# Transformer trunk: sink attention, gated FFN, pooling mix, routed mixture of experts

A Trainium2 kernel in raw Bass, and a series of changes to it. Each change is traced through the code, then its result is given.

The kernel runs each engine as its own program inside one block, ordered only by explicit semaphore waits. After attention, the dense FFN and the pooling mix, PE walks eight experts: it gathers tokens through banks 6 and 7 into `xg`, forms gate and up products in banks 0 to 3, transposes the hidden tiles, runs the down product in `bank[2]` and scatters the result back to `xres`. Each expert serves 64 base rows, and 32 extension rows under `ext > 0`, whose products use `bank[4]`, `bank[5]` and `bank[3]`. SP streams twelve weight chunks per expert through six `ring` slots and reloads a slot once both the base and the extension counters say it was read. If `over` is set, further rounds run in a loop up to `NIT`; otherwise `final(NE)` closes the expert part.

## The inputs

The reference program's inputs, by name, type and shape:

~~~text
x: float32 [1, 256, 1024]
attn_norm: float32 [1, 1024]
attn_w_qkv: float32 [1, 1024, 1536]
attn_sinks: float32 [1, 16]
attn_w_o: float32 [1, 1024, 1024]
ffn_norm: float32 [1, 1024]
ffn_w_gate: float32 [1, 1024, 2816]
ffn_w_up: float32 [1, 1024, 2816]
ffn_w_down: float32 [1, 2816, 1024]
pool_norm: float32 [1, 1024]
pool_w: float32 [1, 4, 256, 256]
pool_scale: float32 [1, 1024]
moe_norm: float32 [1, 1024]
moe_w_router: float32 [1, 1024, 8]
moe_w_gate: float32 [1, 8, 1024, 3584]
moe_w_up: float32 [1, 8, 1024, 3584]
moe_w_down: float32 [1, 8, 3584, 1024]
final_norm: float32 [1024]
~~~

## The kernel

This version passes the check below. Parts that the changes do not touch are left out, as marked.

~~~python
from contextlib import ExitStack
import concourse.bass as bass
from concourse import mybir
F32 = mybir.dt.float32
I32 = mybir.dt.int32
U32 = mybir.dt.uint32
ALU = mybir.AluOpType
ACT = mybir.ActivationFunctionType
AX_X = mybir.AxisListType.X
P = 128
BANK = 512
D, S, T = 1024, 256, 2
KD = D // P
HD, NH, NKV = 64, 16, 4
QW, KVW = NH * HD, NKV * HD
F0 = 2816
NE, FE = 8, 3584
EPS = 1e-5
WINDOWS = (2, 4, 8, 16)
FAR = 2.56e32
SLOTS = 6
LEAD_SLOTS = 4
SLOT = 7168
FFN_TILES = (6, 6, 5, 5)
NFT = sum(FFN_TILES)
FH = FE // 2
FJ = FH // 4
NI = FH // P
ID = NI // 2
BASE, EXT = 64, 32
CAP = BASE + EXT
ROUNDS = -(-S // CAP)
NIT = ROUNDS * NE
C_QKV, C_WO, C_FFN = 0, 3, 5
C_POOL = C_FFN + 12
C_MOE = C_POOL + 1
PER_IT = 12
MOE_SLOT = (4, 5, 2, 3, 0, 1)
assert NFT * P == F0 and PER_IT % SLOTS == 0 and ID * D == SLOT and KD * 2 * FJ == SLOT
UNITS = ((0, 0), (0, 1), (1, 0), (1, 1))
HTR_BANK = (0, 1, 4, 5)
def batches_of(u):
    sizes = [2 * (n + 1) for _, n in UNITS]
    first = sum(sizes[:u])
    pairs = [(b, kt) for b in range(2) for kt in ((1,) if UNITS[u][1] == 0 else (0, 1))]
    return [(first + i, b, kt) for i, (b, kt) in enumerate(pairs)]
class Steps:
    def __init__(self, eng, sem):
        self.eng, self.sem, self.n, self.loop = eng, sem, 0, 0
    def step(self, ins):
        ins.then_inc(self.sem, 1)
        self.n += 1
    def wait(self):
        self.eng.wait_ge(self.sem, self.n + self.loop)
    def link(self, ins):
        self.step(ins)
        self.wait()
def trunk_kernel(nc, x, norm_gains, attn_w_qkv, attn_sinks, attn_w_o, ffn_w_gate, ffn_w_up,
                 ffn_w_down, pool_w, pool_scale, moe_w_router, moe_w_gate,
                 moe_w_up, moe_w_down, final_norm, out):
    with ExitStack() as ctx:
        def sb(name, shape, dt=F32):
            return ctx.enter_context(nc.sbuf_tensor(name, shape, dt))
        def sem(name):
            return ctx.enter_context(nc.semaphore(name))
        bank = [ctx.enter_context(nc.psum_tensor(f"bank{i}", [P, BANK], F32)) for i in range(8)]
# ... lines 67 to 141 left out
        OVER, COL = NIT + 2, NIT + 3
# ... lines 143 to 230 left out
        def out_rows(t):
            return ring[5][:, t * D:t * D + D]
        def cols(i, a, w):
            return ring[i][:, 0:a * w].rearrange("p (a w) -> p a w", a=a)
        def piece(w, at, a, n):
            return w[at:at + P * a * n].rearrange("(p a n) -> p a n", p=P, a=a)
# ... lines 237 to 261 left out
        assert len(read_by) == C_MOE
        def moe_slot(c):
            return MOE_SLOT[c % SLOTS]
        def moe_full(it, c):
            return landed[moe_slot(c)] + 32 * it + 16 * (c // SLOTS + 1)
        block = ctx.enter_context(nc.Block())
        @block.sync
        def _(sp):
# ... lines 270 to 277 left out
            def load_chunk(it, e, c):
                s = moe_slot(c)
                if c < 8:
                    w = (moe_w_up if c % 2 else moe_w_gate)[bass.ds(e, 1), c // 2]
                else:
                    w = moe_w_down[bass.ds(e, 1), c - 8]
                sp.dma_start(ring[s][:, :], w.rearrange("o p n -> (o p) n")).then_inc(full[s], 16)
            for n, (dst, src) in list(enumerate(stream))[1:]:
                if n == 2:
# ... lines 287 to 299 left out
            def load_expert(it, e, first=False):
                for c in range(2 if first else 0, PER_IT):
                    if c >= SLOTS:
                        b = c - SLOTS
                        sp.wait_ge(up_done if b % 2 else gate_done, 4 * it + b // 2 + 1)
                        sp.wait_ge(upx_done if b % 2 else gatex_done, 4 * it + b // 2 + 1)
                    elif first:
                        sp.wait_ge(*read_by[C_MOE - SLOTS + c])
                    elif c < 2:
                        sp.wait_ge(up_done if c else gate_done, 4 * it)
                        sp.wait_ge(upx_done if c else gatex_done, 4 * it)
                    else:
                        sp.wait_ge(down_done, 4 * it + c - 5)
                        sp.wait_ge(downx_done, 4 * it + c - 5)
                    load_chunk(it, e, c)
            load_expert(0, 0, first=True)
# ... lines 316 to 319 left out
            with sp.If(over > 0):
# ... lines 321 to 324 left out
                sp.wait_ge(gate_done, 4 * NIT)
                sp.wait_ge(gatex_done, 4 * NIT)
            with sp.Else():
                sp.wait_ge(gate_done, 4 * NE)
                sp.wait_ge(gatex_done, 4 * NE)
            sp.dma_start(final_b, final_norm.rearrange("(a d) -> a d", a=1).broadcast_to([P, D])).then_inc(final_in, 16)
            for t in range(T):
# ... lines 332 to 338 left out
            def select(t, pattern, base, mult, op, fill):
                own.link(nc.gpsimd.affine_select(out=t, in_=t, compare_op=op, fill=fill, base=base,
                                                 pattern=pattern, channel_multiplier=mult))
# ... lines 342 to 378 left out
        def _(act):
            own = Steps(act, act_step)
            def preload(func):
                own.wait()
                own.step(nc.scalar.activation(warm[:, :], eps_t[:, :], func))
            act.wait_ge(ident_ready, 1)
            own.step(nc.scalar.activation(warm[:, :], eps_t[:, :], ACT.Sqrt))
            def norm(q, t):
                if q == 0:
                    act.wait_ge(x_in[t], 16)
                else:
                    act.wait_ge(x_ready, T * (q - 1) + t + 1)
                own.link(nc.scalar.activation(nrm[:, t, :], xres[:, t, :], ACT.Square,
                                              accum_out=ssq[:, t:t + 1]))
                nc.scalar.activation(std[:, t:t + 1], ssq[:, t:t + 1], ACT.Sqrt, bias=eps_t[:, 0:1],
                                     scale=1.0 / D).then_inc(std_ready, 1)
            for t in range(T):
                norm(0, t)
            def queries(m):
                for i in (2 * m, 2 * m + 1):
                    act.wait_ge(qkv_done, i + 3)
                    nc.scalar.activation(qT[:, 2 * i:2 * i + 2, :],
                                         bank[4 + i][:, :].rearrange("p (a s) -> p a s", a=2),
                                         ACT.Copy, scale=HD ** -0.5).then_inc(q_ready, 1)
            queries(0)
            preload(ACT.Exp)
            def exps(u, n):
                act.wait_ge(negm_ready, u + 1)
                w0 = P if n == 0 else 0
                for h in range(8):
                    pr = prob[u % 2][:, h // 4, h % 4, w0:]
                    own.step(nc.scalar.activation(pr, pr, ACT.Exp, bias=negm[:, u % 2, h:h + 1],
                                                  accum_out=rsum[:, u % 2, h:h + 1]))
                nc.scalar.activation(esink[:, u % 2, :], esink[:, u % 2, :], ACT.Exp).then_inc(exp_done, 1)
            def keep_pT(u):
                if u >= 1:
                    act.wait_ge(pv_done, u)
                for bt, b, kt in batches_of(u):
                    act.wait_ge(pt_done, bt + 1)
                    nc.scalar.activation(pT[:, b, kt, :, :],
                                         bank[4 + bt % 2][:, :].rearrange("p (i q) -> p i q", i=4),
                                         ACT.Copy).then_inc(pt_ready, 1)
            def keep_o(u, m, n):
                act.wait_ge(pv_done, u + 1)
                nc.scalar.activation(oT[:, 4 * m:4 * m + 4, n * P:n * P + P],
                                     bank[6 + u % 2][:, :].rearrange("p (i q) -> p i q", i=4),
                                     ACT.Copy).then_inc(o_ready, 1)
# ... lines 426 to 457 left out
            def flag(at):
                one = flags[0:1, at:at + 1] if isinstance(at, int) else flags[0:1, bass.ds(at, 1)]
                return act.value_load(one, min_val=0, max_val=1)
            def expert(it):
                ext = flag(it + 1)
                for j in range(4):
# ... lines 464 to 468 left out
                    with act.If(ext > 0):
                        act.wait_ge(gatex_done, 4 * it + j + 1)
                        if j >= 1:
                            act.wait_ge(hidx_ready, 4 * it + j)
                        nc.scalar.activation(silx[0:64, :], bank[4][64:128, 0:FJ],
                                             ACT.Copy).then_inc(oddg_ready, 1)
                        act.wait_ge(gatex_ready, 4 * it + j + 1)
                        nc.scalar.activation(silx[0:64, :], silx[0:64, :],
                                             ACT.Silu).then_inc(silx_ready, 1)
                        act.wait_ge(upx_done, 4 * it + j + 1)
                        nc.scalar.activation(hidx[0:64, j * FJ:j * FJ + FJ], bank[5][64:128, 0:FJ],
                                             ACT.Copy).then_inc(oddu_ready, 1)
# ... lines 481 to 484 left out
                for b in (0, 2):
                    act.wait_ge(htr_done, 4 * it + b + 1)
                    i, n = 4 * b, min(4, NI - 4 * b)
                    nc.scalar.activation(hg[:, i:i + n, :],
                                         bank[HTR_BANK[b]][:, 0:n * P].rearrange("p (i s) -> p i s", i=n),
                                         ACT.Copy).then_inc(hgA_ready, 1)
                with act.If(ext > 0):
                    act.wait_ge(hxtr_done, 2 * it + 1)
# ... lines 493 to 495 left out
                with act.Else():
                    act.sem_inc(hgxA_ready, 1)
                act.wait_ge(ctr_done, it + 2)
                nc.scalar.activation(sc[:, :, :], bank[4][:, :].rearrange("p (a q) -> p a q", a=4),
                                     ACT.Copy).then_inc(sc_ready, 1)
                act.wait_ge(down_done, 4 * it + 4)
                nc.scalar.activation(y[0:64, 0, :], bank[2][0:64, :], ACT.Copy).then_inc(y_ready, 1)
# ... lines 503 to 517 left out
        def _(dve):
            own = Steps(dve, dve_step)
            def norm(q, t):
                dve.wait_ge(std_ready, T * q + t + 1)
                own.link(nc.vector.reciprocal(rstd[:, t:t + 1], std[:, t:t + 1]))
                nc.vector.tensor_scalar(nrm[:, t, :], xres[:, t, :], rstd[:, t:t + 1], None,
                                        ALU.mult).then_inc(nrm_ready, 1)
            def gained(dst, src, gi, n):
                g = gains[:, gi:gi + n].rearrange("p (k o) -> p k o", o=1)
                return nc.vector.tensor_tensor(dst, src, g.broadcast_to([P, n, dst.shape[2]]), ALU.mult)
            def keep_hT(t, gi, banks, first, to=hT):
                for kh in range(2):
                    n = 2 * t + kh
                    dve.wait_ge(tr_done, first + n + 1)
                    gained(to[:, 4 * kh:4 * kh + 4, t * P:t * P + P],
                           bank[banks + n][:, :].rearrange("p (k s) -> p k s", k=4),
                           gi + 4 * kh, 4).then_inc(hT_ready, 1)
            def add_x(t, banks, wait, value):
                dve.wait_ge(wait, value)
                for h in range(2):
                    xs = xres[:, t, h * BANK:h * BANK + BANK]
                    ins = nc.vector.tensor_tensor(xs, bank[banks + 2 * t + h][:, :], xs, ALU.add)
                    if h == 0:
                        own.step(ins)
                    else:
                        own.wait()
                        ins.then_inc(x_ready, 1)
# ... lines 545 to 586 left out
            def normalise(u, n):
                w0 = P if n == 0 else 0
                dve.wait_ge(exp_done, u + 1)
                rd = rden[:, u % 2, :]
                own.link(nc.vector.tensor_tensor(rd, rsum[:, u % 2, :], esink[:, u % 2, :], ALU.add))
                own.link(nc.vector.reciprocal(rd, rd))
                pr = prob[u % 2][:, :, :, w0:].rearrange("p b i k -> p (b i) k")
                r = rd.rearrange("p (h o) -> p h o", o=1).broadcast_to([P, 8, 2 * P - w0])
                nc.vector.tensor_tensor(pr, pr, r, ALU.mult).then_inc(prob_ready, 1)
# ... lines 596 to 615 left out
            def keep_poolT(t):
                for kh in range(2):
                    dve.wait_ge(pooled, 2 * t + kh + 1)
                    gained(poolT[:, 4 * kh:4 * kh + 4, t * P:t * P + P],
                           bank[2 * t + kh][:, :].rearrange("p (k s) -> p k s", k=4),
                           2 * KD + 4 * kh, 4).then_inc(poolT_ready, 1)
# ... lines 622 to 627 left out
            def add_mix(t, h):
                dve.wait_ge(mix_done if h else mixh_done, t + 1)
                xs = xres[:, t, h * BANK:h * BANK + BANK]
                if h:
                    dve.wait_ge(xh_ready, t + 1)
                nc.vector.tensor_tensor(xs, bank[4 + 2 * t + h][:, :], xs,
                                        ALU.add).then_inc(x_ready if h else xh_ready, 1)
# ... lines 635 to 658 left out
            def flag(at, top=1):
                one = flags[0:1, at:at + 1] if isinstance(at, int) else flags[0:1, bass.ds(at, 1)]
                return dve.value_load(one, min_val=0, max_val=top)
            def column(it):
                return flag(it + COL, NIT)
            def dispatch(col, side):
                for t in range(T):
                    nc.vector.tensor_scalar(disp[:, t, side * CAP:side * CAP + CAP], iota_f[:, 0:CAP],
                                            slot[:, t, bass.ds(col, 1)], None,
                                            ALU.is_equal).then_inc((disp_part, disp_ready)[t], 1)
            def keep_xg(e, side):
                for h in range(2):
                    dve.wait_ge(gather_done, 2 * e + h + 1)
                    gained(xg[:, 4 * h:4 * h + 4, side * CAP:side * CAP + CAP],
                           bank[6 + h][:, 0:4 * CAP].rearrange("p (k s) -> p k s", k=4),
                           3 * KD + 4 * h, 4).then_inc(xg_ready, 1)
            def keep_pair(e, half):
                for b in range(2):
                    k = 4 * half + 2 * b
                    dve.wait_ge(gather_done, 2 * e + 2 * half + b + 1)
                    gained(xg[:, k:k + 2, :], bank[6 + b][:, 0:4 * CAP].rearrange("p (k s) -> p k s", k=2),
                           3 * KD + k, 2).then_inc(xg_ready, 1)
            def scattered(n, t, banks=6):
                for h in range(2):
                    dve.wait_ge(scat_done, 2 * (n * T + t) + h + 1)
                    hs = slice(h * BANK, h * BANK + BANK)
                    nc.vector.tensor_tensor(xres[:, t, hs], bank[banks + h][:, :], xres[:, t, hs],
                                            ALU.add).then_inc(xadd_done, 1)
# ... lines 687 to 697 left out
            def turns(v):
                return v.rearrange("p (n b) -> p b n", b=2)
# ... lines 700 to 727 left out
            dve.wait_ge(zeros_ready, 1)
            def expert(it, looped=False):
                ext = flag(it + 1)
                dve.wait_ge(ctr_done, it + 1)
                col = column(it)
                dve.wait_ge(xadd_done, 4 * it + 4)
                for t in range(T):
                    nc.vector.tensor_scalar(dispw[:, t, :], slot_id[:, :], slot[:, t, bass.ds(col, 1)],
                                            comb[:, t, bass.ds(col, 1)], ALU.is_equal,
                                            ALU.mult).then_inc(dispw_ready, 1)
                for j in range(4):
                    js = slice(j * FJ, j * FJ + FJ)
# ... lines 740 to 743 left out
                    with dve.If(ext > 0):
                        dve.wait_ge(oddg_ready, 4 * it + j + 1)
                        nc.vector.tensor_tensor(silx[0:64, :], bank[4][0:64, 0:FJ], silx[0:64, :],
                                                ALU.add).then_inc(gatex_ready, 1)
                        dve.wait_ge(oddu_ready, 4 * it + j + 1)
                        nc.vector.tensor_tensor(hidx[0:64, js], bank[5][0:64, 0:FJ], hidx[0:64, js],
                                                ALU.add).then_inc(upx_ready, 1)
                        dve.wait_ge(silx_ready, 4 * it + j + 1)
                        dve.wait_ge(upx_ready, 4 * it + j + 1)
                        nc.vector.tensor_tensor(hidx[0:64, js], hidx[0:64, js], silx[0:64, :],
                                                ALU.mult).then_inc(hidx_ready, 1)
# ... lines 755 to 775 left out
                for b in (1, 3):
# ... lines 777 to 780 left out
                    nc.vector.tensor_copy(hg[:, i:i + n, :],
                                          bank[HTR_BANK[b]][:, 0:n * P].rearrange("p (i s) -> p i s", i=n)
                                          ).then_inc(hgV_ready, 1)
                with dve.If(ext > 0):
                    dve.wait_ge(hxtr_done, 2 * it + 2)
# ... lines 786 to 792 left out
                with dve.If(ext > 0):
                    dve.wait_ge(downx_done, 4 * it + 4)
                    for h in range(2):
                        hp = slice(64 - 64 * h, 128 - 64 * h)
# ... lines 797 to 799 left out
            def final(n, t):
                if t == 0:
                    dve.wait_ge(xadd_done, 4 * n + 4)
                scattered(n, t, (6, 0)[t])
                dve.wait_ge(xadd_done, 4 * n + 2 * t + 6)
                dve.sem_inc(x_ready, 1)
# ... lines 806 to 834 left out
        def _(pe):
            mm = nc.tensor.matmul
            def chunk_landed(n):
                pe.wait_ge(full[ready_at[n][0]], ready_at[n][1])
            def transposes(q, banks, ts=range(T)):
                for t in ts:
                    pe.wait_ge(nrm_ready, T * q + t + 1)
                    for kh in range(2):
                        for k in range(4):
                            c = (4 * kh + k) * P
                            last = nc.tensor.transpose(bank[banks + 2 * t + kh][:, k * P:k * P + P],
                                                       nrm[:, t, c:c + P], ident[:, :])
                        last.then_inc(tr_done, 1)
# ... lines 848 to 852 left out
            def values_of(t, ks):
                for k in ks:
                    last = mm(bank[7][:, t * KVW:t * KVW + KVW], hT[:, k, t * P:t * P + P],
                              w[:, k, KVW:2 * KVW], start=k == 0, stop=k == KD - 1)
                return last
# ... lines 858 to 863 left out
            for m in range(2):
                for k in range(KD):
                    last = mm(bank[0][:, m * S:m * S + S], w[:, k, m * P:m * P + P], hT[:, k, :],
                              start=k == 0, stop=k == KD - 1)
            last.then_inc(qkv_done, 1)
            values_of(1, range(KD)).then_inc(qkv_done, 1)
            def queries(m, pairs=range(4)):
                chunk_landed(C_QKV + 1 + m)
                w = stream[C_QKV + 1 + m][0]
                for i in pairs:
                    for k in range(KD):
                        for b in range(2):
                            c = (4 * b + i) * HD
                            last = mm(bank[4 + 2 * m + i // 2][64 * b:64 * b + 64, (i % 2) * S:(i % 2) * S + S],
                                      w[:, k, c:c + HD], hT[:, k, :], start=k == 0, stop=k == KD - 1)
                    if i % 2:
                        last.then_inc(qkv_done, 1)
            def scores(u, m, n):
# ... lines 882 to 887 left out
                for i in range(4):
                    for b in range(2):
                        last = mm(bank[2 * b + i // 2][:, (i % 2) * 2 * P + w0:(i % 2 + 1) * 2 * P],
                                  qT[64 * b:64 * b + 64, 4 * m + i, n * P:n * P + P],
                                  kT[64 * b:64 * b + 64, m, 0:2 * P - w0], start=True, stop=True)
                last.then_inc(s_done, 1)
            def keys_down(u):
                pe.wait_ge(prob_ready, u + 1)
                for bt, b, kt in batches_of(u):
                    if bt >= 2:
                        pe.wait_ge(pt_ready, bt - 1)
                    else:
                        pe.wait_ge(q_ready, 2)
                    for i in range(4):
                        last = nc.tensor.transpose(bank[4 + bt % 2][:, i * P:i * P + P],
                                                   prob[u % 2][:, b, i, kt * P:kt * P + P], ident[:, :])
                    last.then_inc(pt_done, 1)
            def values(u, m, n):
# ... lines 906 to 911 left out
                for kt in kts:
                    for b in range(2):
                        g = 2 * m + b
                        last = mm(bank[6 + u % 2][64 * b:64 * b + 64, :],
                                  vv[:, n - 1 + kt, g * HD:g * HD + HD],
                                  pT[:, b, kt, :, :].rearrange("p i q -> p (i q)"),
                                  start=kt == kts[0], stop=kt == 1)
                last.then_inc(pv_done, 1)
            def project(m, t, tiles_of_block=range(4)):
                pe.wait_ge(o_ready, 2 * m + 2)
                chunk_landed(C_WO + m)
                w = cols((C_WO + m) % LEAD_SLOTS, 4, D)
                for i in tiles_of_block:
                    for h in range(2):
                        last = mm(bank[2 * t + h][:, :], oT[:, 4 * m + i, t * P:t * P + P],
                                  w[:, i, h * BANK:h * BANK + BANK], start=m == 0 and i == 0,
                                  stop=m == 1 and i == 3)
                if i == 3 and (m == 1 or t == 1):
                    last.then_inc(proj_done, 1)
            queries(0)
# ... lines 932 to 953 left out
            def unit(u, ts):
                j = next(i for i in range(4) if u < tiles[i])
                f = (u - tiles[j] + FFN_TILES[j]) * P
                for half in range(2):
                    w = stream[C_FFN + 2 * j + half][0]
                    for k in range(KD):
                        last = mm(bank[u % 4][:, half * S + ts.start:half * S + ts.stop], w[:, k, f:f + P],
                                  hT[:, k, ts], start=k == 0, stop=k == KD - 1)
                return last
            chunk_landed(C_FFN)
            chunk_landed(C_FFN + 1)
# ... lines 965 to 982 left out
            for j, n in enumerate(FFN_TILES):
# ... lines 984 to 990 left out
                for t, f in order:
                    for h in range(2):
                        last = mm(bank[4 + 2 * t + h][:, :], aT[:, u + f, t * P:t * P + P],
                                  w[:, f, h * BANK:h * BANK + BANK], start=u + f == 0, stop=u + f == NFT - 1)
                    if j == 3 and f == n - 1 and t == 0:
                        last.then_inc(down0_done, 1)
                last.then_inc(down0_done, 1)
                u += n
            def pool_mix(t, src):
                for kh in range(2):
                    for k in range(4):
                        c = 4 * kh + k
                        b0 = S if src == 1 else t * P
                        last = mm(bank[2 * t + kh][:, k * P:k * P + P], nrm[:, src, c * P:c * P + P],
                                  band[:, c // 2, b0:b0 + P], start=src == 0 and k == 0,
                                  stop=src == t and k == 3)
                    if src == t:
                        last.then_inc(pooled, 1)
            def keep_busy(n):
                for _ in range(n):
                    nc.tensor.transpose(bank[7][:, 0:P], ident[:, :], ident[:, :])
            pe.wait_ge(nrm_ready, 2 * T + 1)
            pe.wait_ge(band_ready, 1)
# ... lines 1014 to 1018 left out
            w = stream[C_POOL][0]
            def map_groups(t, half):
                pe.wait_ge(poolT_ready, 2 * t + half + 1)
                for g in (2 * half, 2 * half + 1):
                    for k in range(2):
                        last = mm(bank[4 + 2 * t + half][:, (g % 2) * 2 * P:(g % 2 + 1) * 2 * P],
                                  poolT[:, 2 * g + k, t * P:t * P + P], w[:, 2 * g + k, :],
                                  start=k == 0, stop=k == 1)
                last.then_inc(mix_done if half else mixh_done, 1)
            def raw_transposes(t):
                for kh in range(2):
                    if kh == 0:
                        pe.wait_ge(xh_ready, t + 1)
                    else:
                        pe.wait_ge(x_ready, 2 * T + t + 1)
                    for k in range(4):
                        c = (4 * kh + k) * P
                        last = nc.tensor.transpose(bank[2 * t + kh][:, k * P:k * P + P],
                                                   xres[:, t, c:c + P], ident[:, :])
                    last.then_inc(tr_done, 1)
            def logits(t):
                for k in range(KD):
                    if k % 4 == 0:
                        pe.wait_ge(rT_ready, 2 * t + k // 4 + 1)
                    last = mm(bank[4 + t][:, 0:NE], rT[:, k, t * P:t * P + P], router[:, k, :],
                              start=k == 0, stop=k == KD - 1)
                last.then_inc(logits_done, 1)
# ... lines 1046 to 1058 left out
            pe.wait_ge(mask_ready, 1)
            mm(bank[0][:, 0:NE], upper[:, :], mask[:, 0, :], start=True, stop=True)
            mm(bank[0][:, NE:2 * NE], ones[:, :], mask[:, 0, :], start=True, stop=False)
            keep_busy(6)
            pe.wait_ge(mask_ready, 2)
            mm(bank[0][:, NE:2 * NE], upper[:, :], mask[:, 1, :], start=False, stop=True).then_inc(rank_done, 1)
            mm(bank[1][:, 0:NE], ones[:, :], mask[:, 0, :], start=True, stop=False)
            mm(bank[1][:, 0:NE], ones[:, :], mask[:, 1, :], start=False, stop=True).then_inc(rank_done, 1)
            keep_busy(4)
            def gather(e, side):
                pe.wait_ge(disp_ready, e + 1)
                pe.wait_ge(disp_part, e + 1)
                for k in range(KD):
                    for t in range(T):
                        last = mm(bank[6 + k // 4][:, (k % 4) * CAP:(k % 4) * CAP + CAP],
                                  nrm[:, t, k * P:k * P + P], disp[:, t, side * CAP:side * CAP + CAP],
                                  start=t == 0, stop=t == 1)
                    if k % 4 == 3:
                        last.then_inc(gather_done, 1)
            def gather_pair(e, half, second):
                def tokens(n):
                    for k in range(4 * half, 4 * half + 4):
                        at = (k % 2) * 2 * CAP
                        for t in range(T):
                            last = mm(bank[6 + k % 4 // 2][:, at:at + n], nrm[:, t, k * P:k * P + P],
                                      disp[:, t, 0:n], start=t == 0, stop=t == 1)
                        if k % 2:
                            last.then_inc(gather_done, 1)
                pe.wait_ge(disp_ready, e + 2)
                pe.wait_ge(disp_part, e + 2)
                if half:
                    pe.wait_ge(xg_ready, 2 * e + 2)
                with pe.If(second > 0):
                    tokens(2 * CAP)
                with pe.Else():
                    tokens(CAP + BASE)
            def scatter(ext, n, t, banks):
                with pe.If(ext > 0):
                    for h in range(2):
                        mm(bank[banks + h][:, :], sc[:, T * h + t, :], y[:, h, :],
                           start=True, stop=True).then_inc(scat_done, 1)
                with pe.Else():
                    for h in range(2):
                        hp = slice(64 * h, 64 * h + 64)
                        mm(bank[banks + h][:, :], sc[hp, T * h + t, :], y[hp, h, :],
                           start=True, stop=True).then_inc(scat_done, 1)
            def gate_up(it, j, ext, looped):
                side = 0 if looped else (it % 2) * CAP
                apart = not looped and it == 0 and j == 0
                def overflow(up):
                    w = ring[moe_slot(2 * j + up)][:, :].rearrange("p (k h c) -> p k h c", k=KD, h=2)
                    if j >= 1:
                        pe.wait_ge(upx_ready if up else gatex_ready, 4 * it + j)
                    elif not up:
                        pe.wait_ge(sc_ready, it + 1)
                    for k in range(KD):
                        for h in range(2):
                            q = 64 * (k % 2) + 32 * h
                            last = mm(bank[4 + up][q:q + 32, 0:FJ], xg[:, k, side + BASE:side + CAP], w[:, k, h, :],
                                      start=k < 2, stop=k >= KD - 2)
                    last.then_inc(upx_done if up else gatex_done, 1)
                for up in range(2):
                    c = 2 * j + up
                    pe.wait_ge(full[moe_slot(c)], moe_full(it, c))
                    if j >= 2:
                        pe.wait_ge(hid_ready if up else sil_ready, 4 * it + j - 1)
                    elif j == 1:
                        pe.wait_ge(yx_ready if up else y_ready, 2 * it + 2)
                    w = ring[moe_slot(c)][:, :].rearrange("p (k h c) -> p k h c", k=KD, h=2)
                    for k in range(KD):
                        if j == 0 and up == 0 and (looped or it < 2):
                            if k % 4 == 0:
                                pe.wait_ge(xg_ready, 2 * it + k // 4 + 1)
                        elif j == 0 and up == 0 and k % 2 == 0:
                            pe.wait_ge(xg_ready, 4 * (it // 2) + k // 2 + 1)
                        for h in range(2):
                            last = mm(bank[2 * (j % 2) + up][64 * h:64 * h + 64, 0:FJ], xg[:, k, side:side + BASE],
                                      w[:, k, h, :], start=k == 0, stop=k == KD - 1)
                    last.then_inc(up_done if up else gate_done, 1)
                    if apart:
                        with pe.If(ext > 0):
                            overflow(up)
                        with pe.Else():
                            pe.sem_inc(upx_done if up else gatex_done, 1)
                    else:
                        with pe.If(ext < 1):
                            pe.sem_inc(upx_done if up else gatex_done, 1)
                        with pe.Else():
                            pass
                if apart:
                    return
                with pe.If(ext > 0):
                    for up in range(2):
                        overflow(up)
                with pe.Else():
                    pass
            def flag(at):
                one = flags[0:1, at:at + 1] if isinstance(at, int) else flags[0:1, bass.ds(at, 1)]
                return pe.value_load(one, min_val=0, max_val=1)
            def expert(it, extp, ext, looped=False):
                gate_up(it, 0, ext, looped)
                behind = looped or it > 0
                if behind:
                    pe.wait_ge(y_ready, 2 * it + 2)
                    pe.wait_ge(yx_ready, 2 * it + 2)
                    pe.wait_ge(sc_ready, it + 1)
                    scatter(extp, it, 0, 6)
                gate_up(it, 1, ext, looped)
                if behind:
                    pe.wait_ge(xadd_done, 4 * it + 6)
                    scatter(extp, it, 1, 6)
                gate_up(it, 2, ext, looped)
                gate_up(it, 3, ext, looped)
                pair = not looped and it % 2 == 1 and it < NE - 1
                pe.wait_ge(xadd_done, 4 * it + 8)
                if looped:
                    gather(it + 1, 0)
                elif it == 0:
                    gather(1, 1)
                elif pair:
                    second = flag(it + 2)
                for b in range(4):
                    if pair and b % 2 == 0:
                        gather_pair(it + 1, b // 2, second)
                    pe.wait_ge(hid_ready, 4 * it + min(b + 3, 4) if b < 2 else 4 * it + 4)
                    if b >= 2:
                        pe.wait_ge(hidx_ready, 4 * it + 4)
                    for i in range(4 * b, min(4 * b + 4, NI)):
                        last = nc.tensor.transpose(bank[HTR_BANK[b]][:, (i % 4) * P:(i % 4) * P + P],
                                                   hid[:, i * P:i * P + P], ident[:, :])
                    last.then_inc(htr_done, 1)
                if looped:
                    pe.wait_ge(xg_ready, 2 * it + 4)
                elif it < NE - 1:
                    pe.wait_ge(xg_ready, 4 * ((it + 1) // 2) + 4)
                with pe.If(ext > 0):
                    for b in range(2):
                        for i in range(7):
                            c = (7 * b + i) * P
                            last = nc.tensor.transpose(bank[6 + b][:, i * 64:i * 64 + 64],
                                                       hidx[0:64, c:c + P], ident[0:64, 0:64])
                        last.then_inc(hxtr_done, 1)
                with pe.Else():
                    pe.sem_inc(hxtr_done, 2)
                pe.wait_ge(hgA_ready, 2 * it + 1)
                pe.wait_ge(hgV_ready, 2 * it + 1)
                for d in range(4):
                    c = 8 + d
                    if d == 1:
                        pe.wait_ge(hgA_ready, 2 * it + 2)
                        pe.wait_ge(hgV_ready, 2 * it + 2)
                        pe.wait_ge(dispw_ready, 2 * it + 2)
                        for a in range(2):
                            for t in range(T):
                                last = nc.tensor.transpose(bank[4][:, (2 * a + t) * P:(2 * a + t + 1) * P],
                                                           dispw[:, t, a * P:a * P + P], ident[:, :])
                        last.then_inc(ctr_done, 1)
                    pe.wait_ge(full[moe_slot(c)], moe_full(it, c))
                    w = cols(moe_slot(c), ID, D)
                    half, i0 = d // 2, (d % 2) * ID
                    for i in range(ID):
                        for h in range(2):
                            last = mm(bank[2][64 * h:64 * h + 64, :],
                                      hg[:, i0 + i, half * BASE:half * BASE + BASE],
                                      w[:, i, h * BANK:h * BANK + BANK],
                                      start=d == 0 and i == 0, stop=d == 3 and i == ID - 1)
                    last.then_inc(down_done, 1)
                    with pe.If(ext < 1):
                        pe.sem_inc(downx_done, 1)
                    with pe.Else():
                        pass
                    if d % 2 == 0:
                        continue
                    with pe.If(ext > 0):
                        pe.wait_ge(hgxA_ready, it + 1)
                        pe.wait_ge(hgxV_ready, it + 1)
                        for ii in range(NI):
                            w = cols(moe_slot(c - 1 + ii // ID), ID, D)
                            for h in range(2):
                                q = 64 - 64 * h + 32 * (ii % 2)
                                last = mm(bank[3][q:q + 32, :], hgx[:, ii, half * EXT:half * EXT + EXT],
                                          w[:, ii % ID, h * BANK:h * BANK + BANK],
                                          start=half == 0 and ii < 2, stop=half == 1 and ii >= NI - 2)
                            if ii % ID == ID - 1:
                                last.then_inc(downx_done, 1)
                    with pe.Else():
                        pass
            def final(n):
                ext = pe.value_load(flags[0:1, n:n + 1], min_val=0, max_val=1)
                pe.wait_ge(sc_ready, n + 1)
                pe.wait_ge(y_ready, 2 * n + 2)
                pe.wait_ge(yx_ready, 2 * n + 2)
                pe.wait_ge(xg_ready, 2 * n + 2 if n > NE else 2 * n)
                scatter(ext, n, 0, 6)
                scatter(ext, n, 1, 0)
            gather(0, 0)
            pe.wait_ge(flags_ready, 1)
            pe.wait_ge(zeros_ready, 1)
            ext = flag(0)
            for it in range(NE):
                extp, ext = ext, flag(it + 1)
                expert(it, extp, ext)
            over = pe.value_load(flags[0:1, OVER:OVER + 1], min_val=0, max_val=1)
            with pe.If(over > 0):
                gather(NE, 0)
                with pe.Fori(NE, NIT, 1) as it:
                    expert(it, flag(it), flag(it + 1), looped=True)
                final(NIT)
            with pe.Else():
                final(NE)
_INS = ["x", "norm_gains", "attn_w_qkv", "attn_sinks", "attn_w_o", "ffn_w_gate", "ffn_w_up",
        "ffn_w_down", "pool_w", "pool_scale", "moe_w_router", "moe_w_gate",
        "moe_w_up", "moe_w_down", "final_norm"]
_NORMS = ("attn_norm", "ffn_norm", "pool_norm", "moe_norm")
def _laid_out(inputs):
    import numpy as np
    laid = {name: np.asarray(inputs[name]) for name in _INS if name != "norm_gains"}
    laid["norm_gains"] = np.stack([np.asarray(inputs[name]).reshape(KD, P) for name in _NORMS]).reshape(4 * KD, P).T
    laid["attn_w_qkv"] = laid["attn_w_qkv"].reshape(KD, P, 3, BANK).transpose(2, 1, 0, 3)
    laid["attn_w_o"] = laid["attn_w_o"].reshape(2, 2, 4, HD, D).transpose(0, 1, 3, 2, 4).reshape(2, P, 4, D)
    at = [sum(FFN_TILES[:j]) for j in range(4)]
    for name in ("ffn_w_gate", "ffn_w_up"):
        w = laid[name].reshape(KD, P, F0).transpose(1, 0, 2)
        laid[name] = np.concatenate([w[:, :, f * P:(f + n) * P].reshape(-1) for f, n in zip(at, FFN_TILES)])
    w = laid["ffn_w_down"].reshape(NFT, P, D).transpose(1, 0, 2)
    laid["ffn_w_down"] = np.concatenate([w[:, f:f + n].reshape(-1) for f, n in zip(at, FFN_TILES)])
    laid["pool_w"] = laid["pool_w"].reshape(KD, P, 2 * P).transpose(1, 0, 2)
    for name in ("moe_w_gate", "moe_w_up"):
        w = laid[name].reshape(NE, KD, P, 2, 4, FJ).transpose(0, 4, 2, 1, 3, 5)
        laid[name] = w.reshape(NE, 4, P, SLOT)
    laid["moe_w_down"] = laid["moe_w_down"].reshape(NE, 4, ID, P, D).transpose(0, 1, 3, 2, 4).reshape(NE, 4, P, SLOT)
    return laid
def kernel(**inputs):
    import numpy as np
    import concourse.bacc as bacc
    from concourse.bass_utils import run_bass_kernel_spmd
    nc = bacc.Bacc("TRN2", target_bir_lowering=False, num_devices=1, dynamic_dma_scratch_size=512)
    laid = _laid_out(inputs)
    arrays, args = {}, []
    for name in _INS:
        a = np.ascontiguousarray(laid[name])
        arrays[name] = a
        args.append(nc.dram_tensor(name, a.shape, mybir.dt.from_np(a.dtype), kind="ExternalInput").ap())
    args.append(nc.dram_tensor("out", (1, S, D), F32, kind="ExternalOutput").ap())
    trunk_kernel(nc, *args)
    r = run_bass_kernel_spmd(nc, [arrays], core_ids=[0])
    return r.results[0]["out"]
~~~

## The check

Each version is built for the chip and then run in the instruction-level simulator with its race detector on. The run must end, and the outputs must be finite and agree with the reference within bounds. A version can fail by a data race (a PSUM bank conflict among them), a semaphore race, a deadlock, NaN or inf, wrong values, a read of memory that it has not written, or a refusal by the build. The simulator fills memory that was never written with NaN and refuses most reads of bytes that still belong to an earlier tile.

## Change 1, to the kernel above

~~~diff
--- before.py
+++ after.py
@@ -1248,7 +1248,7 @@
                 pe.wait_ge(sc_ready, n + 1)
                 pe.wait_ge(y_ready, 2 * n + 2)
                 pe.wait_ge(yx_ready, 2 * n + 2)
-                pe.wait_ge(xg_ready, 2 * n + 2 if n > NE else 2 * n)
+                pe.wait_ge(xg_ready, 2 * n + 2)
                 scatter(ext, n, 0, 6)
                 scatter(ext, n, 1, 0)
             gather(0, 0)
~~~

The change makes `final` wait for `xg_ready` at `2 * n + 2` in all cases, where before the value was `2 * n` unless `n > NE`. Two things are to be checked: whether banks 6 and 7 have been read by the last `gained` copies before `scatter` writes them, and whether `xg_ready` reaches `2 * n + 2` on both the `over` branch and its `Else`.

Every copy out of banks 6 and 7 in `keep_xg` or `keep_pair` adds 1 to `xg_ready`. The last gather before `final(NE)` is the pair issued at `it == 5`. In that iteration PE also passes `pe.wait_ge(xg_ready, 4 * ((it + 1) // 2) + 4)`, which is 16. Those copies have therefore read the banks long before `scatter` writes them.

`gather(0, 0)` and `gather(1, 1)` feed 2 copies each, and the pairs at `it` 1, 3 and 5 feed 4 each: 4 + 12 = 16. On the `over` branch `gather(NE, 0)` adds 2 and the 16 looped experts add 32, so `final(NIT)` finds the 50 it asks for. The `Else` branch holds `final(NE)` alone, which asks for 18.

A seventeenth copy would be `keep_xg` with `e` at 8, waiting for `gather_done` at 17. PE has raised that 16 times, and the next gather sits in the branch not taken. PE stands before `scatter(ext, n, 0, 6)`, so `scat_done` stays put and `scattered` on DVE waits for it. With `over` at 0 neither engine can move.

Verdict: it deadlocks.

Result: the version deadlocked.

~~~text
DeadlockException: Deadlock detected!
simulate(): machine quiescent with 15 timeline(s) still parked — deadlock:
  The program has branches, so an instruction said to be still to come may never run.
  Core 0: PE is stuck at I-10225 (CompareAndBranch, just before kernel.py:1098): xg_ready (Sem162) is 16 and must be >= 18. DVE I-3521 (TensorTensor, kernel.py:527) would have added 1, but DVE has gone past it and it hasn't run.
  Core 0: DVE is stuck at I-3752 (TensorTensor, kernel.py:685): scat_done
~~~

## Change 2, to the kernel above

~~~diff
--- before.py
+++ after.py
@@ -1223,12 +1223,14 @@
                                       w[:, i, h * BANK:h * BANK + BANK],
                                       start=d == 0 and i == 0, stop=d == 3 and i == ID - 1)
                     last.then_inc(down_done, 1)
-                    with pe.If(ext < 1):
-                        pe.sem_inc(downx_done, 1)
-                    with pe.Else():
-                        pass
-                    if d % 2 == 0:
-                        continue
+                    apart = not looped and it == 0
+                    if not apart:
+                        with pe.If(ext < 1):
+                            pe.sem_inc(downx_done, 1)
+                        with pe.Else():
+                            pass
+                        if d % 2 == 0:
+                            continue
                     with pe.If(ext > 0):
                         pe.wait_ge(hgxA_ready, it + 1)
                         pe.wait_ge(hgxV_ready, it + 1)
~~~

The change skips, for expert 0, the `downx_done` increment under `ext < 1` and the `continue` on even `d`, so the overflow block is reached at every `d`. Two things are to be checked: whether `downx_done` rises by exactly one per `d` on both branches of `ext`, and whether `moe_slot(c - 1 + ii // ID)` names landed down chunks of the right half at every `d`.

For expert 0 `apart` is true, so every `downx_done` increment must come from the overflow block. With `ext > 0` it runs `for ii in range(NI):`, 14 values, and `if ii % ID == ID - 1:` holds at 6 and 13. That is two increments per `d`, 8 in all where 4 are counted on. With `ext < 1` the `Else` holds only `pass`, so there are none, and SP would wait without end at chunk 2 of expert 1 for `downx_done` at 1.

At `d == 0`, `c` is 8, so `moe_slot(c - 1 + ii // ID)` is `moe_slot(7)` for `ii` 0 to 6. `MOE_SLOT[1]` is 5: the first matmul into `bank[3]` reads `ring[5]`, the slot of up chunk 7. SP refills that slot with chunk 1 of expert 1 once `up_done` and `upx_done` reach 4, and the `j == 3` products have already brought them there. PE last waited on `full[5]` for `landed[5] + 32`; the refill takes it to `landed[5] + 48`.

No wait orders that read against the refill. On the `ext > 0` branch this race at `ii == 0` precedes the first surplus increment, and the missing counts belong to the opposite branch.

Verdict: it fails with a data race.

Result: the version failed with a data race.

~~~text
RaceCondition: Single-core race (core 0)
READ(ring5) without proper synchronization with prior op WRITE(ring5) that updates full5 to 48, but this READ only waited on full5 >= 32. The prior op is SDMA packets on HWDGE queue of SP (qSPDynamicHW) engines 0,1,2,3,4,5,6,7,8,9,10,11,12,13,14,15 (#38 on engine 0).
Prior Instruction I-140 :  SP DMACopy wait:S[upx_done]>=4 out=[dt.float32@ring5_set:[[7168, 128], [1, 7168]], R64[SP_bcreg0_lo:SP_bcreg0_hi]] in=[dt.float32@moe_w_up_set:R[SP_tmp_135][[7168, 128], [1, 7168]], R64[SP_bcreg0_lo:SP_bcreg0_hi]] queue=qSPDynamicHW mode=Copy oob_is_err=True cce_op=AluOpType.bypass single_packet=False ant_dge_precooked=True  update:S[full5]+=16
[cut]
~~~

## Change 3, to the kernel above

~~~diff
--- before.py
+++ after.py
@@ -1200,19 +1200,16 @@
                         last.then_inc(hxtr_done, 1)
                 with pe.Else():
                     pe.sem_inc(hxtr_done, 2)
-                pe.wait_ge(hgA_ready, 2 * it + 1)
-                pe.wait_ge(hgV_ready, 2 * it + 1)
+                pe.wait_ge(hgA_ready, 2 * it + 2)
+                pe.wait_ge(hgV_ready, 2 * it + 2)
+                pe.wait_ge(dispw_ready, 2 * it + 2)
+                for a in range(2):
+                    for t in range(T):
+                        last = nc.tensor.transpose(bank[4][:, (2 * a + t) * P:(2 * a + t + 1) * P],
+                                                   dispw[:, t, a * P:a * P + P], ident[:, :])
+                last.then_inc(ctr_done, 1)
                 for d in range(4):
                     c = 8 + d
-                    if d == 1:
-                        pe.wait_ge(hgA_ready, 2 * it + 2)
-                        pe.wait_ge(hgV_ready, 2 * it + 2)
-                        pe.wait_ge(dispw_ready, 2 * it + 2)
-                        for a in range(2):
-                            for t in range(T):
-                                last = nc.tensor.transpose(bank[4][:, (2 * a + t) * P:(2 * a + t + 1) * P],
-                                                           dispw[:, t, a * P:a * P + P], ident[:, :])
-                        last.then_inc(ctr_done, 1)
                     pe.wait_ge(full[moe_slot(c)], moe_full(it, c))
                     w = cols(moe_slot(c), ID, D)
                     half, i0 = d // 2, (d % 2) * ID
~~~

The change moves the four `dispw` transposes into `bank[4]`, with their three waits, from `d == 1` to before the down loop. Two things are to be checked: whether `bank[4]` has been emptied of the `hid` transposes and overflow gate sums before they write it, and whether the awaited counts of `hgA_ready`, `hgV_ready` and `dispw_ready` are reached without any down matmul of this expert.

With `ext > 0`, the gate sums in `bank[4]` are read by ACT's copy of partitions 64 to 127 and by DVE's add of 0 to 63. The add raises `gatex_ready`, the Silu waits for it, and the product with `silx` raises `hidx_ready`. PE waits for `hidx_ready` at `4 * it + 4` before the `b == 2` transposes fill `HTR_BANK[2]`, bank 4. ACT copies that bank as the second step of `for b in (0, 2):`, which makes `hgA_ready` `2 * it + 2`. The moved transposes wait for exactly that value, so the bank is empty.

ACT's two copies wait for `htr_done` up to `4 * it + 3`, and PE raises it four times ahead of the down loop; ACT's wait on `down_done` stands after them. The tiles that DVE copies in `for b in (1, 3):` come from the same four groups. Both `dispw` writes stand earlier in DVE's in-order program. They wait for `ctr_done` at `it + 1`, a count from before this expert's own transposes, and for `xadd_done` at `4 * it + 4`, while PE has itself passed `4 * it + 8`. No awaited count needs a down matmul of this expert.

Verdict: it passes the check.

Result: the version passed the check.

## Change 4, on top of change 3

~~~diff
--- before.py
+++ after.py
@@ -1104,19 +1104,6 @@
                            start=True, stop=True).then_inc(scat_done, 1)
             def gate_up(it, j, ext, looped):
                 side = 0 if looped else (it % 2) * CAP
-                apart = not looped and it == 0 and j == 0
-                def overflow(up):
-                    w = ring[moe_slot(2 * j + up)][:, :].rearrange("p (k h c) -> p k h c", k=KD, h=2)
-                    if j >= 1:
-                        pe.wait_ge(upx_ready if up else gatex_ready, 4 * it + j)
-                    elif not up:
-                        pe.wait_ge(sc_ready, it + 1)
-                    for k in range(KD):
-                        for h in range(2):
-                            q = 64 * (k % 2) + 32 * h
-                            last = mm(bank[4 + up][q:q + 32, 0:FJ], xg[:, k, side + BASE:side + CAP], w[:, k, h, :],
-                                      start=k < 2, stop=k >= KD - 2)
-                    last.then_inc(upx_done if up else gatex_done, 1)
                 for up in range(2):
                     c = 2 * j + up
                     pe.wait_ge(full[moe_slot(c)], moe_full(it, c))
@@ -1135,21 +1122,23 @@
                             last = mm(bank[2 * (j % 2) + up][64 * h:64 * h + 64, 0:FJ], xg[:, k, side:side + BASE],
                                       w[:, k, h, :], start=k == 0, stop=k == KD - 1)
                     last.then_inc(up_done if up else gate_done, 1)
-                    if apart:
-                        with pe.If(ext > 0):
-                            overflow(up)
-                        with pe.Else():
-                            pe.sem_inc(upx_done if up else gatex_done, 1)
-                    else:
-                        with pe.If(ext < 1):
-                            pe.sem_inc(upx_done if up else gatex_done, 1)
-                        with pe.Else():
-                            pass
-                if apart:
-                    return
+                    with pe.If(ext < 1):
+                        pe.sem_inc(upx_done if up else gatex_done, 1)
+                    with pe.Else():
+                        pass
                 with pe.If(ext > 0):
                     for up in range(2):
-                        overflow(up)
+                        w = ring[moe_slot(2 * j + up)][:, :].rearrange("p (k h c) -> p k h c", k=KD, h=2)
+                        if j >= 1:
+                            pe.wait_ge(upx_ready if up else gatex_ready, 4 * it + j)
+                        elif not up:
+                            pe.wait_ge(sc_ready, it + 1)
+                        for k in range(KD):
+                            for h in range(2):
+                                q = 64 * (k % 2) + 32 * h
+                                last = mm(bank[4 + up][q:q + 32, 0:FJ], xg[:, k, side + BASE:side + CAP], w[:, k, h, :],
+                                          start=k < 2, stop=k >= KD - 2)
+                        last.then_inc(upx_done if up else gatex_done, 1)
                 with pe.Else():
                     pass
             def flag(at):
~~~

The change drops the `apart` case of `gate_up`, so expert 0 at `j == 0` runs both overflow products after both main products, as elsewhere. Two things are to be checked: whether nothing the up product waits for depends on `gatex_done` of the same `j`, and whether `gatex_done` and `upx_done` each rise by exactly one per `j` on both branches of `ext`.

At `it == 0` and `j == 0` the up product waits only for `full[moe_slot(c)]` with `c` at 1: the `xg_ready` waits need `up == 0`, and the other two need `j >= 2` or `j == 1`. In `load_expert(0, 0, first=True)` the loop starts at chunk 2, chunks 2 to 5 wait on `read_by`, and `gatex_done` first appears at `c == 6`. For `j >= 2` the awaited `hid_ready` count `4 * it + j - 1` belongs to round `j - 2`. The overflow products wait for `sc_ready` or for the previous round's `gatex_ready` and `upx_ready`. Nothing ahead of an up product needs `gatex_done` of its own `j`.

With `ext < 1`, `pe.sem_inc(upx_done if up else gatex_done, 1)` runs once for each `up`, and the later block is skipped. With `ext > 0`, the first `Else` passes, and each overflow product attaches one increment to its last matmul. Each counter gains 1 per `j`, 4 per expert, which matches SP's `4 * it + b // 2 + 1`. A slot is refilled only after the overflow matmuls that read it have completed, and SP waits for `gate_done` or `up_done` besides.

Verdict: it passes the check.

Result: the version passed the check.

## Change 5, to the kernel above

~~~diff
--- before.py
+++ after.py
@@ -1223,17 +1223,19 @@
                                       w[:, i, h * BANK:h * BANK + BANK],
                                       start=d == 0 and i == 0, stop=d == 3 and i == ID - 1)
                     last.then_inc(down_done, 1)
-                    with pe.If(ext < 1):
-                        pe.sem_inc(downx_done, 1)
-                    with pe.Else():
-                        pass
-                    if d % 2 == 0:
-                        continue
+                    apart = not looped and it == 0
+                    if not apart:
+                        with pe.If(ext < 1):
+                            pe.sem_inc(downx_done, 1)
+                        with pe.Else():
+                            pass
+                        if d % 2 == 0:
+                            continue
                     with pe.If(ext > 0):
                         pe.wait_ge(hgxA_ready, it + 1)
                         pe.wait_ge(hgxV_ready, it + 1)
-                        for ii in range(NI):
-                            w = cols(moe_slot(c - 1 + ii // ID), ID, D)
+                        for ii in range(i0 if apart else 0, i0 + ID):
+                            w = cols(moe_slot(8 + 2 * half + ii // ID), ID, D)
                             for h in range(2):
                                 q = 64 - 64 * h + 32 * (ii % 2)
                                 last = mm(bank[3][q:q + 32, :], hgx[:, ii, half * EXT:half * EXT + EXT],
@@ -1242,7 +1244,8 @@
                             if ii % ID == ID - 1:
                                 last.then_inc(downx_done, 1)
                     with pe.Else():
-                        pass
+                        if apart:
+                            pe.sem_inc(downx_done, 1)
             def final(n):
                 ext = pe.value_load(flags[0:1, n:n + 1], min_val=0, max_val=1)
                 pe.wait_ge(sc_ready, n + 1)
~~~

The change runs expert 0's overflow down product chunk by chunk, at every `d`, while other experts keep it at odd `d`. Two things are to be checked: whether `downx_done` rises by exactly one per `d` on both branches of `ext`, and whether every `ii` reads through `moe_slot(8 + 2 * half + ii // ID)` a chunk already waited for, with `bank[3]` started and stopped once per half-row group.

For expert 0 with `ext > 0`, `ii` runs from `i0` to `i0 + 6`, so `if ii % ID == ID - 1:` holds once per `d`, at 6 or 13. With `ext < 1` the `Else` adds 1 under `if apart:`. Other experts add 1 per `d` when `ext < 1`; otherwise they run `ii` 0 to 13 at odd `d` and add 2 there. Every path gives 4 per expert. For expert 0, the increment at each `d` follows the last read of chunk `8 + d`, whose slot SP then refills.

With `half` at `d // 2`, the index `8 + 2 * half + ii // ID` is 8, 9, 10 and 11 for `d` 0 to 3: the chunk just awaited by `pe.wait_ge(full[moe_slot(c)], moe_full(it, c))`. At odd `d` of other experts the first seven `ii` use the chunk awaited one `d` earlier. `hgx` is awaited from `d == 0`, and the `hxtr_done` count behind it is raised before the loop.

In `bank[3]`, `q` names four 32-row groups. Each starts once, at `ii` 0 or 1 of `half` 0, and stops once, at `ii` 12 or 13 of `half` 1. The Trainium skill's page "PSUM — Partial Sum Buffer" confines a start's clearing to its bank and quadrants, so the matmuls between into `bank[2]` and `bank[4]` leave the sums open.

Verdict: it passes the check.

Result: the version passed the check.

## Change 6, on top of change 4

~~~diff
--- before.py
+++ after.py
@@ -1234,7 +1234,7 @@
                 pe.wait_ge(sc_ready, n + 1)
                 pe.wait_ge(y_ready, 2 * n + 2)
                 pe.wait_ge(yx_ready, 2 * n + 2)
-                pe.wait_ge(xg_ready, 2 * n + 2 if n > NE else 2 * n)
+                pe.wait_ge(xg_ready, 2 * n + 2)
                 scatter(ext, n, 0, 6)
                 scatter(ext, n, 1, 0)
             gather(0, 0)
~~~

The change replaces the conditional `xg_ready` value in `final` by `2 * n + 2` for every `n`. Two things are to be checked: whether the gathers issued before `final(NE)` and before `final(NIT)` each bring `xg_ready` to that value, and whether `scatter` finds banks 6 and 7 already read by the copies into `xg`.

`gather` raises `gather_done` at `k` 3 and 7, `gather_pair` twice per half, and DVE answers each with one copy that adds 1 to `xg_ready`. Before the branch PE issues `gather(0, 0)`, `gather(1, 1)` and the pairs at `it` 1, 3 and 5: 2 + 2 + 12 = 16. Ahead of `final(NIT)` come `gather(NE, 0)` and 16 looped gathers, 34 more, which makes the 50 that `2 * n + 2` asks for. Ahead of `final(NE)` in the `Else` stands no gather, yet `2 * n + 2` is 18.

Banks 6 and 7 need nothing beyond 16. The pair at `it == 5` is the last gather to fill them on that path, and PE waits there for `4 * ((it + 1) // 2) + 4`, which is 16, before going on.

The missing two increments have no source on that path. PE waits for copies 17 and 18; the first, `keep_xg` with `e` at 8, needs `gather_done` at 17; only `gather(NE, 0)` would supply it, and that lies on the branch not taken. `scatter(ext, n, 0, 6)` stays behind PE's wait, so DVE's `final` never gets its `scat_done`. With `over` at 0 the program stops there.

Verdict: it deadlocks.

Result: the version deadlocked.

~~~text
DeadlockException: Deadlock detected!
simulate(): machine quiescent with 15 timeline(s) still parked — deadlock:
  The program has branches, so an instruction said to be still to come may never run.
  Core 0: PE is stuck at I-10211 (CompareAndBranch, just before kernel.py:1098): xg_ready (Sem162) is 16 and must be >= 18. DVE I-3521 (TensorTensor, kernel.py:527) would have added 1, but DVE has gone past it and it hasn't run.
  Core 0: PL is stuck at I-10241 (EventSemaphore): barrier_Pool_Activatio
~~~
